# A change to a kernel

A Trainium2 kernel in Tile for eight cores. Each change is traced through the code before it is run; then its result is given, and at the end why.

## The inputs

From the reference program:

~~~python
D_MODEL = 1024
BATCH = 1
SEQ = 1024
DEPTH = 1
CHUNK = 64
Q_BLOCK = 128
PLE_DIM = 256
GLA_HEADS = 4
GLA_DK = D_MODEL // 8
GLA_DV = D_MODEL // 4
GLA_LOWRANK = 16
GLA_TAU = 16.0
SB_HEADS = 8
SB_DH = D_MODEL // 8
GLA_QK = GLA_HEADS * GLA_DK
GLA_V = GLA_HEADS * GLA_DV
SB_W = SB_HEADS * SB_DH
EPS = 1e-6
kernel_name = "hybrid_gla_stickbreak_gated_block"
_drawn_inputs = setup_float32
def setup_float32(seed: int = 0) -> dict:
    key = jax.random.key(0)
    ks = jax.random.split(key, 16)
    d_in = _d_in()
    f32 = jnp.float32
    def nrm(k, shape, fan_in):
        return jax.random.normal(k, shape, f32) * (fan_in ** -0.5)
    def gain(k, shape):
        return 1.0 + 0.05 * jax.random.normal(k, shape, f32)
    return {
        "x": jax.random.normal(ks[0], (BATCH, SEQ, D_MODEL), f32),
        "p": jax.random.normal(ks[1], (DEPTH, BATCH, SEQ, PLE_DIM), f32),
        "g_mix": gain(ks[2], (DEPTH, D_MODEL)),
        "w_in": nrm(ks[3], (DEPTH, D_MODEL, d_in), D_MODEL),
        "w_alpha": nrm(ks[4], (DEPTH, GLA_LOWRANK, GLA_QK), GLA_LOWRANK),
        "b_alpha": 0.5 + 0.1 * jax.random.normal(ks[5], (DEPTH, GLA_QK), f32),
        "g_gla_out": gain(ks[6], (DEPTH, GLA_HEADS, GLA_DV)),
        "w_out_gla": nrm(ks[7], (DEPTH, GLA_V, D_MODEL), GLA_V),
        "w_out_sb": nrm(ks[8], (DEPTH, SB_W, D_MODEL), SB_W),
        "w_out": nrm(ks[9], (DEPTH, D_MODEL, D_MODEL), D_MODEL),
        "g_ple": gain(ks[10], (DEPTH, D_MODEL)),
        "w_ple_gate": nrm(ks[11], (DEPTH, D_MODEL, D_MODEL), D_MODEL),
        "w_ple": nrm(ks[12], (DEPTH, PLE_DIM, D_MODEL), PLE_DIM),
        "g_final": gain(ks[13], (D_MODEL,)),
    }
def setup_float32(seed=0):
    import zlib
    import numpy as np
    out = dict(_drawn_inputs(seed))
    spreads = {}
    factors = {'b_alpha': 4.586, 'g_gla_out': 3.976, 'g_ple': 20.903}
    for name, (base, spread) in spreads.items():
        noise = np.random.default_rng([zlib.crc32(name.encode()), seed]).standard_normal(out[name].shape)
        drawn = base * np.exp(spread * noise) if base else spread * noise
        out[name] = __import__('jax').numpy.asarray(drawn.astype(out[name].dtype))
    for name, factor in factors.items():
        out[name] = (out[name] * factor).astype(out[name].dtype)
    return out
def setup_inputs():
    return {k: jnp.asarray(v).astype(jnp.bfloat16) for k, v in setup_float32(0).items()}
~~~

## The kernel

This version passes the check below. Parts that the changes do not touch are left out, as marked.

~~~python
import numpy as np
import concourse.bass as bass
import concourse.tile as tile
from concourse import libnrt, mybir
from concourse.masks import make_identity
from concourse.kernels.custom_comms.mesh import (
    tile_mesh_allgather_device,
    tile_mesh_alltoall_device,
)
BF = mybir.dt.bfloat16
F16 = mybir.dt.float16
F32 = mybir.dt.float32
ACTF = mybir.ActivationFunctionType
ALU = mybir.AluOpType
GROUPS = [list(range(8))]
EPS = 1e-6
OFF_QA, OFF_KA, OFF_VA, OFF_LR, OFF_GA = 0, 512, 1024, 2048, 2064
OFF_QB, OFF_KB, OFF_VB, OFF_GB, OFF_M = 3088, 4112, 5136, 6160, 7184
def input_shard_spec():
    pair = ("core_a", "core_b")
    return {
        "w_alpha": (None, None, pair),
        "b_alpha": (None, pair),
        "g_gla_out": (None, pair, None),
    }
def kernel(tc, ins, outs):
# ... lines 27 to 36 left out
    with ExitStack() as st:
        cp = st.enter_context(tc.sbuf_pool(name="const", bufs=1))
        wp = st.enter_context(tc.sbuf_pool(name="wts", bufs=1))
        big = st.enter_context(tc.sbuf_pool(name="big", bufs=1))
        KB = 1024
        RX, RM, RH, RW, RT = 0, 16 * KB, 48 * KB, 64 * KB, 86 * KB
        RB = 94 * KB
# ... lines 44 to 46 left out
        pz = st.enter_context(tc.psum_pool(name="pz", bufs=4))
        po = st.enter_context(tc.psum_pool(name="po", bufs=1))
        xt = []
        def xload(i):
            t = big.tile([128, 1024], BF, name=f"xt{i}", offset=RX + i * 2 * KB)
            nc.sync.dma_start(out=t[:], in_=x_d[i * 128:(i + 1) * 128, :])
            xt.append(t)
        wnext = [RW]
        def wload(off, n, name):
            t = big.tile([128, 8, n], BF, name=name, offset=wnext[0])
            wnext[0] += 16 * n
            nc.sync.dma_start(out=t[:], in_=w_in[:, :, bass.ds(off, n)])
            return t
        hT = big.tile([128, 8, 1024], BF, name="hT", offset=RH)
        pm = cp.tile([8, 128], BF, name="pm")
        prow = cp.tile([11, 128], BF, name="prow")
# ... lines 63 to 80 left out
        wva = big.tile([128, 8, 272], BF, name="wva", offset=wnext[0])
# ... lines 82 to 84 left out
        wal = wp.tile([16, 128], BF, name="wal")
        nc.sync.dma_start(out=wal[:], in_=ins["w_alpha"][0])
        wka = wload(OFF_KA + head * 128, 128, "wka")
        wqa = wload(OFF_QA + head * 128, 128, "wqa")
        x_own = sp.tile([128, 1024], BF, name="x_own")
        p_own = sp.tile([128, 256], BF, name="p_own")
# ... lines 91 to 93 left out
        flag_t = nc.inline_tensor(np.tile(np.array([[0.0], [1.0]], np.float32), (4, 128)).reshape(8, 128), name="flagtab")
        flag = cp.tile([128, 1], F32, name="flag")
        nc.sync.dma_start(out=flag[:], in_=flag_t[bass.ds(pid, 1), :].rearrange("o p -> p o"))
        wm = big.tile([128, 8, 2048], BF, name="wm", offset=RM)
        nc.sync.dma_start(out=wm[:], in_=w_in[:, :, OFF_M:OFF_M + 2048])
        def wfull(key, name, k=8, off=None, later=None):
            t = wp.tile([128, k, 1024], BF, name=name) if off is None else big.tile([128, k, 1024], BF, name=name, offset=off)
            i = nc.sync.dma_start(out=t[:], in_=ins[key][0].rearrange("(k p) c -> p k c", p=128))
            if later is not None:
                tc.add_manual_dep(i.ins, later.ins.name, mybir.DependencyInfo(mybir.DependencyClass.Sync, mybir.DependencyReason.DATA),
                                  reason="exchange before weights")
            return t
        wpl = wfull("w_ple", "wpl", 2)
        wos = wfull("w_out_sb", "wos")
        gfin = cp.tile([128, 1024], BF, name="gfin")
        nc.sync.dma_start(out=gfin[:], in_=ins["g_final"][:].unsqueeze(0).to_broadcast([128, 1024]))
        ident = cp.tile([128, 128], BF, name="ident")
        make_identity(nc, ident[:])
        ones = cp.tile([128, 128], BF, name="ones")
        nc.gpsimd.memset(ones[:], 1.0)
        mhalf = cp.tile([128, 1], F32, name="mhalf")
        nc.gpsimd.memset(mhalf[:], -0.5)
        nc.scalar.preload_act_table_set("silu_and_others")
        def rows_to_cols(rows, n, name):
            pt = pz.tile([128, 8, 128], BF, name="pt", tag="z")
            nc.tensor.transpose(pt[:, 0, 0:(n + 1) // 2 * 2][:, 0:n], rows[:], ident[0:n, 0:n])
            c = cp.tile([128, n], F32, name=name)
            nc.vector.tensor_copy(out=c[:], in_=pt[:, 0, 0:n])
            return c
        NOSYNC = mybir.DependencyInfo(mybir.DependencyClass.NoSync, mybir.DependencyReason.DATA)
        def after(inst, *prev):
            for q in prev:
                tc.add_manual_dep(inst.ins, q.ins.name, NOSYNC, reason="activation table order")
            return inst
        silu_insts, sp_insts, exp_insts, pre = [], [], [], []
        def act_sp(**kw):
            sp_insts.append(after(nc.scalar.activation(func=ACTF.Softplus, **kw), pre[0]))
        def act_el(**kw):
            i = after(nc.scalar.activation(**kw), pre[1])
            exp_insts.append(i)
            return i
        hTo = sp.tile([128, 8, 128], BF, name="hTo")
        ssx = cp.tile([128, 8], F32, name="ssx")
        rsn = cp.tile([128, 8], F32, name="rsn")
        rsB = sp.tile([128, 1024], F32, name="rsB")
        def tr_tile(i):
            pt = pz.tile([128, 8, 128], BF, name="pt", tag="z")
            for k in range(8):
                nc.tensor.transpose(pt[:, k, :], xt[i][:, k * 128:(k + 1) * 128], ident[:])
            return pt
        def gain_hT(hf):
            for k in range(8):
                h = hT[:, k, hf * 512:(hf + 1) * 512]
                nc.vector.tensor_scalar(out=h, in0=h, scalar1=gm[:, k:k + 1], scalar2=None, op0=ALU.mult)
        def sumsq_tile(i):
            junk = sb.tile([128, 1024], BF, name="junk", bufs=1)
            nc.scalar.activation(out=junk[:], in_=xt[i][:], func=ACTF.Square, accum_out=ssx[:, i:i + 1])
        def rs_diag(hf):
# ... lines 152 to 154 left out
            rhi = cp.tile([128, 4], BF, name=f"rhi{hf}")
            nc.gpsimd.tensor_copy(out=rhi[:], in_=rsn[:, sl])
            rlo = cp.tile([128, 4], BF, name=f"rlo{hf}")
            nc.gpsimd.tensor_tensor(out=rlo[:], in0=rsn[:, sl], in1=rhi[:], op=ALU.subtract)
            dg = sb.tile([128, 2, 4, 128], BF, name="dg", tag="dgh", bufs=1)
# ... lines 160 to 163 left out
        def rs_row(hf, dg, scalar):
            ps = po.tile([128, 512], F32, name="oT")
            for part in range(2):
                nc.tensor.matmul(ps[:], lhsT=ones[:], rhs=dg[:, part].rearrange("p a b -> p (a b)"), start=(part == 0), stop=(part == 1))
            if scalar:
                nc.scalar.copy(out=rsB[:, hf * 512:(hf + 1) * 512], in_=ps[:])
            else:
                nc.vector.tensor_copy(out=rsB[:, hf * 512:(hf + 1) * 512], in_=ps[:])
        def projT(w, col, m, src, lo, n=512, z=False):
            ps = pz.tile([128, 512], F32, name="z", tag="z") if z else pacc.tile([128, 512], F32, name="acc")
            for k in range(8):
                nc.tensor.matmul(ps[:m, :n], lhsT=w[:, k, col:col + m], rhs=src[:, k, lo:lo + n],
                                 start=(k == 0), stop=(k == 7))
            return ps
        xoff = [RX]
        def xtmp(name):
            t = big.tile([128, 512], F32, name=name, offset=xoff[0])
            xoff[0] += 2 * KB
            return t
        def silu_from(ps, rsb, name):
            g = xtmp(name + "_g")
            nc.vector.tensor_tensor(out=g[:], in0=ps, in1=rsb, op=ALU.mult)
            r = sp.tile([128, 512], BF, name=name)
            silu_insts.append(nc.scalar.activation(out=r[:], in_=g[:], func=ACTF.Silu))
            return r
        scale = 128.0 ** -0.5
        sgb, sga = [], []
        qTb = sp.tile([128, 1024], BF, name="qTb")
        kTb = sp.tile([128, 1024], BF, name="kTb")
        def sb_gate(hf, ps):
            sgb.append(silu_from(ps[:], rsB[:, hf * 512:(hf + 1) * 512], f"sgb{hf}"))
        def sb_k(hf, ps):
            sl = slice(hf * 512, (hf + 1) * 512)
            nc.vector.tensor_tensor(out=kTb[:, sl], in0=ps[:], in1=rsB[:, sl], op=ALU.mult)
        def sb_q(hf, ps):
            sl = slice(hf * 512, (hf + 1) * 512)
            nc.vector.scalar_tensor_tensor(out=qTb[:, sl], in0=ps[:], scalar=scale, in1=rsB[:, sl], op0=ALU.mult, op1=ALU.mult)
        ntri = cp.tile([128, 128], F16, name="ntri")
        nc.gpsimd.memset(ntri[:], -1.0)
        nc.gpsimd.affine_select(out=ntri[:], in_=ntri[:], compare_op=ALU.is_gt, fill=0.0, base=0,
                                pattern=[[-1, 128]], channel_multiplier=1)
        nones = cp.tile([128, 128], F16, name="nones")
        nc.gpsimd.memset(nones[:], -1.0)
        m01 = cp.tile([128, 128], F16, name="m01")
        nc.gpsimd.memset(m01[:], 1.0)
        nc.gpsimd.affine_select(out=m01[:], in_=m01[:], compare_op=ALU.is_gt, fill=0.0, base=0,
                                pattern=[[1, 128]], channel_multiplier=-1)
        mpast = cp.tile([128, 4, 128], mybir.dt.int8, name="mpast")
        mfut = cp.tile([128, 4, 128], mybir.dt.int8, name="mfut")
        tm = sb.tile([128, 4, 128], BF, name="tm", tag="q2", bufs=2)
        nc.gpsimd.memset(tm[:], 1.0)
        nc.gpsimd.affine_select(out=tm[:], in_=tm[:], compare_op=ALU.is_ge, fill=0.0, base=0,
                                pattern=[[0, 4], [1, 128]], channel_multiplier=-1)
        nc.gpsimd.memset(tm[0:64, :, 64:128], 0.0)
        nc.gpsimd.tensor_copy(out=mpast[:], in_=tm[:])
        tm2 = sb.tile([128, 4, 128], BF, name="tm2", tag="q2", bufs=2)
        nc.gpsimd.memset(tm2[:], 1.0)
        nc.gpsimd.affine_select(out=tm2[:], in_=tm2[:], compare_op=ALU.is_gt, fill=0.0, base=0,
                                pattern=[[0, 4], [-1, 128]], channel_multiplier=1)
        nc.gpsimd.memset(tm2[64:128, :, 0:64], 0.0)
        nc.gpsimd.tensor_copy(out=mfut[:], in_=tm2[:])
        rmask = cp.tile([128, 8, 64], BF, name="rmask")
        nc.gpsimd.memset(rmask[:], 1.0)
        nc.gpsimd.memset(rmask[:, :, 0:1], 0.0)
        epsb = cp.tile([128, 1], F32, name="epsb")
        nc.gpsimd.memset(epsb[:], EPS)
        warm = big.tile([128, 512], BF, name="warm", offset=RB)
        nc.vector.memset(warm[:], 0.0)
        def warm_up(n):
            ps = po.tile([128, 512], F32, name="oT")
            for _ in range(n):
                nc.tensor.matmul(ps[:], lhsT=warm[:, 0:128], rhs=warm[:], start=True, stop=True)
        hTh = big.tile([128, 8, 512], BF, name="hTh", offset=RT)
        rsBh = sp.tile([128, 512], F32, name="rsBh")
        rsnh = cp.tile([128, 4], F32, name="rsnh")
        st_all = sp.tile([128, 8, 256], BF, name="st_all")
        rso = cp.tile([128, 128], F32, name="rso")
# ... lines 241 to 289 left out
        vb = sp.tile([128, 8, 128], BF, name="vb")
        sendB = sp.tile([128, 8, 128], BF, name="sendB")
        sendA = sp.tile([128, 8, 128], BF, name="sendA")
        va = sp.tile([128, 4, 256], BF, name="va")
        lrN = cp.tile([128, 4, 16], BF, name="lrN")
        nbal = cp.tile([128, 1], F32, name="nbal")
        nc.gpsimd.tensor_scalar(out=nbal[:], in0=bal, scalar1=-1.0, scalar2=None, op0=ALU.mult)
        attn = sp.tile([128, 4, 128], BF, name="attn")
        nc.gpsimd.memset(attn[:], 0.0)
        sm = big.tile([128, 4, 512], BF, name="sm", offset=RW + 8 * KB)
        def acc():
            return pacc.tile([128, 512], F32, name="acc")
        def zt():
            return pz.tile([128, 512], F32, name="z", tag="z")
        def v_proj(b, ps):
            for k in range(8):
                nc.tensor.matmul(ps[:, 0:272], lhsT=hTh[:, k, b * 128:(b + 1) * 128], rhs=wva[:, k, :], start=(k == 0), stop=(k == 7))
            nc.vector.tensor_scalar(out=lrN[:, b, :], in0=ps[:, 256:272], scalar1=rsnh[:, b:b + 1], scalar2=None, op0=ALU.mult)
            nc.vector.tensor_scalar(out=va[:, b, :], in0=ps[:, 0:256], scalar1=rsnh[:, b:b + 1], scalar2=None, op0=ALU.mult)
        def sb_v(b2):
            ps = acc()
            for bb in range(4):
                b = b2 * 4 + bb
                for k in range(8):
                    nc.tensor.matmul(ps[:, bb * 128:(bb + 1) * 128], lhsT=hT[:, k, b * 128:(b + 1) * 128],
                                     rhs=wvb[:, k, :], start=(k == 0 and bb == 0), stop=(k == 7), skip_group_check=True)
            nc.vector.tensor_tensor(out=vb[:, b2 * 4:b2 * 4 + 4, :], in0=ps[:].rearrange("p (a b) -> p a b", b=128),
                                    in1=rsn[:, b2 * 4:b2 * 4 + 4].unsqueeze(2).to_broadcast([128, 4, 128]), op=ALU.mult)
        def block(g, j):
            t0 = max(512 * g, 128 * j)
            return t0, 512 * (g + 1) - t0, t0 - 512 * g, 128 * j >= 512 * g
        Ls, Ms, zs = {}, {}, {}
        moff = {}
        off = RW
        for g, j in [(1, j) for j in range(8)] + [(0, 0), (0, 2)]:
            moff[g, j] = off
            off += 2 * block(g, j)[1]
        moff[0, 1], moff[0, 3] = RX + 2 * KB, RX + 2 * KB + 768
        def sb_z(*blocks):
            for g, j in blocks:
                t0, n, _, _ = block(g, j)
                z = zs[g, j] = zt()
                nc.tensor.matmul(z[:, :n], lhsT=kTb[:, j * 128:(j + 1) * 128], rhs=qTb[:, t0:t0 + n], start=True, stop=True,
                                 skip_group_check=True)
        def sb_L(*blocks):
            for g, j in blocks:
                t0, n, o0, diag = block(g, j)
                L = Ls[g, j] = sp.tile([128, n], F16, name=f"L{g}_{j}")
                act_sp(out=L[:], in_=zs[g, j][:, :n])
                if diag:
                    nc.vector.tensor_tensor(out=L[:, 0:128], in0=L[:, 0:128], in1=m01[:], op=ALU.mult)
        def sb_M(*blocks):
            for g, j in blocks:
                n = block(g, j)[1]
                M = Ms[g, j] = big.tile([128, n], F16, name=f"M{g}_{j}", offset=moff[g, j])
                act_sp(out=M[:], in_=zs[g, j][:, :n], scale=-1.0)
        def sb_LM(*blocks):
            for b in blocks:
                sb_L(b)
                sb_M(b)
        laccs = {}
        loff = [RT]
        def sb_lacc(*blocks):
            for g, j in blocks:
                t0, n, o0, diag = block(g, j)
                a = big.tile([128, n], F16, name=f"la{g}_{j}", offset=loff[0])
                loff[0] += 2 * n
                L = Ls[g, j]
                if (g, j + 1) not in laccs:
                    nc.vector.tensor_copy(out=a[:], in_=L[:])
                else:
                    p = laccs[g, j + 1]
                    m = p.shape[1]
                    nc.vector.tensor_tensor(out=a[:, n - m:n], in0=p[:], in1=L[:, n - m:n], op=ALU.add)
                    if n > m:
                        nc.vector.tensor_copy(out=a[:, 0:n - m], in_=L[:, 0:n - m])
                laccs[g, j] = a
        order = [(0, j) for j in range(3, -1, -1)] + [(1, j) for j in range(7, -1, -1)]
        cs_, betas, ws, oTs = {}, {}, {}, {}
        def sb_cum(g, j):
            n = block(g, j)[1]
            c = cs_[g, j] = zt()
            nc.tensor.matmul(c[:, :n], lhsT=ntri[:], rhs=Ls[g, j][:], start=True, stop=True, skip_group_check=True)
            if (g, j + 1) in laccs:
                p = laccs[g, j + 1]
                m = p.shape[1]
                nc.tensor.matmul(c[:, n - m:n], lhsT=nones[:], rhs=p[:], start=False, stop=True, skip_group_check=True)
        def sb_beta(i):
            g, j = order[i]
            n, diag = block(g, j)[1], block(g, j)[3]
            b = betas[g, j] = big.tile([128, 512], BF, name=f"beta{g}_{j}", offset=RW + 12 * KB + (i % 4) * KB)
            act_el(out=b[:, :n], in_=Ms[g, j][:], func=ACTF.Exp, scale=-1.0)
            if diag:
                nc.gpsimd.affine_select(out=b[:, 0:128], in_=b[:, 0:128], compare_op=ALU.is_gt, fill=0.0, base=0,
                                        pattern=[[1, 128]], channel_multiplier=-1)
        def sb_exp(i):
            g, j = order[i]
            n = block(g, j)[1]
            w = ws[g, j] = sb.tile([128, 512], BF, name="w", tag="w", bufs=4)
            act_el(out=w[:, :n], in_=cs_[g, j][:, :n], func=ACTF.Exp)
        def sb_w(i):
            g, j = order[i]
            n = block(g, j)[1]
            w = ws[g, j]
            nc.vector.tensor_tensor(out=w[:, :n], in0=w[:, :n], in1=betas[g, j][:, :n], op=ALU.mult)
        def sb_pv(i):
            g, j = order[i]
            t0, n, o0, diag = block(g, j)
            if g not in oTs:
                oTs[g] = po.tile([128, 512], F32, name="oT")
            nc.tensor.matmul(oTs[g][:, o0:o0 + n], lhsT=vb[:, j, :], rhs=ws[g, j][:, :n], start=(j == 4 * g + 3), stop=(j == 0),
                             skip_group_check=True)
        def sb_out(g):
            nc.vector.tensor_tensor(out=sendB[:, :, g * 64:64 + g * 64], in0=oTs[g][:].rearrange("p (s t) -> p s t", t=64),
                                    in1=sgb[g][:].rearrange("p (s t) -> p s t", t=64), op=ALU.mult)
        def blocksT(ps, js, w, act, fresh, first=0):
            for i, j in enumerate(js):
                for k in range(8):
                    nc.tensor.matmul(ps[:, (first + i) * 128:(first + i + 1) * 128], lhsT=w(k, j), rhs=act(k),
                                     start=(fresh and i == 0 and k == 0), stop=(k == 7), skip_group_check=True)
        def m_part(q, ps, js):
            blocksT(ps, js, lambda k, j: wm[:, k, (4 * q + j) * 128:(4 * q + j + 1) * 128], lambda k: hTo[:, k, :], js[0] == 0, js[0])
        def m_out(q, ps):
            nc.vector.tensor_tensor(out=sm[:, q, :].rearrange("p (j t) -> p j t", j=4), in0=ps[:].rearrange("p (j t) -> p j t", j=4),
                                    in1=rso[:].unsqueeze(1).to_broadcast([128, 4, 128]), op=ALU.mult)
        def proj_part(ps, w, ks):
            for k in ks:
                nc.tensor.matmul(ps[:], lhsT=w[:, k, :], rhs=hTh[:, k, :], start=(k == 0), stop=(k == 7))
        kd = sp.tile([128, 512], BF, name="kd")
        ki = sp.tile([128, 512], BF, name="ki")
        ke = sp.tile([128, 8, 64], BF, name="ke")
        qd = sp.tile([128, 512], BF, name="qd")
        qi = sp.tile([128, 512], BF, name="qi")
        qD = sp.tile([128, 8, 64], BF, name="qD")
        keT = sp.tile([128, 2, 4, 128], BF, name="keT")
        nc.gpsimd.memset(keT[:], 0.0)
        Sb = sp.tile([128, 9, 256], BF, name="Sb")
        st_mine = sp.tile([128, 256], BF, name="st_mine")
        recvB = big.tile([128, 8, 128], BF, name="recvB", offset=RB)
        recvA = big.tile([128, 8, 128], BF, name="recvA", offset=RB + 2 * KB)
        s8 = sp.tile([128, 256], BF, name="s8")
        pT = sp.tile([128, 2, 128], BF, name="pT")
        ple = big.tile([128, 1024], BF, name="ple", offset=RW + 20 * KB)
        eb = sp.tile([128, 8, 64], F32, name="eb")
        enb = sp.tile([128, 8, 64], F32, name="enb")
        eb2 = eb[:].rearrange("p a b -> p (a b)")
        enb2 = enb[:].rearrange("p a b -> p (a b)")
        ctot = cp.tile([128, 8], F32, name="ctot")
        cinc = cp.tile([128, 9], F32, name="cinc")
        nc.gpsimd.memset(cinc[:, 0:1], 0.0)
        onesf = cp.tile([128, 8], F32, name="onesf")
        nc.gpsimd.memset(onesf[:], 1.0)
        dpre = cp.tile([128, 8], F32, name="dpre")
        with tc.manual_schedule(engines={mybir.EngineType.PE, mybir.EngineType.Activation, mybir.EngineType.DVE}):
            v_proj(0, acc())
            sb_z((0, 3), (0, 2))
            v_proj(1, acc())
            sb_LM((0, 3), (0, 2))
            sb_z((0, 1), (0, 0))
            v_proj(2, acc())
            sb_LM((0, 1), (0, 0))
            v_proj(3, acc())
            sb_z((1, 7), (1, 6))
            ptl = pz.tile([128, 8, 128], BF, name="pt", tag="z")
            for b in range(4):
                nc.tensor.transpose(ptl[0:16, b, :], lrN[:, b, :], ident[:])
            lrT = big.tile([16, 512], BF, name="lrT", offset=RX + 14 * KB)
            nc.vector.tensor_copy(out=lrT[:], in_=ptl[0:16, 0:4, :].rearrange("p a b -> p (a b)"))
            sb_LM((1, 7))
            kps = acc()
            proj_part(kps, wka, range(0, 3))
            ups = acc()
            nc.tensor.matmul(ups[:], lhsT=wal[:], rhs=lrT[:], start=True, stop=True)
            sb_LM((1, 6))
            xoff[0] = RX
            spt = xtmp("spt")
            act_sp(out=spt[:], in_=ups[:], scale=-1.0, bias=nbal[:])
            sb_z((1, 5))
            proj_part(kps, wka, range(3, 6))
            sb_z((1, 4))
            proj_part(kps, wka, range(6, 8))
            cs = big.tile([128, 8, 64], F32, name="cs", offset=RX + 8 * KB)
            cs2 = cs[:].rearrange("p a b -> p (a b)")
            nc.vector.tensor_tensor_scan(out=cs2, data0=rmask[:].rearrange("p a b -> p (a b)"), data1=spt[:],
                                         initial=0.0, op0=ALU.mult, op1=ALU.add)
            nc.vector.tensor_copy(out=ctot[:], in_=cs[:, :, 63])
            nc.vector.tensor_tensor_scan(out=cinc[:, 1:9], data0=onesf[:], data1=ctot[:], initial=0.0,
                                         op0=ALU.mult, op1=ALU.add)
            kn = big.tile([128, 512], F32, name="kn", offset=RX + 10 * KB)
            nc.vector.tensor_tensor(out=kn[:], in0=kps[:], in1=rsBh[:], op=ALU.mult)
            sb_LM((1, 5), (1, 4))
            qps = acc()
            proj_part(qps, wqa, range(0, 3))
            sb_z((1, 3))
            proj_part(qps, wqa, range(3, 7))
            sb_z((1, 2))
            proj_part(qps, wqa, range(7, 8))
            qn = big.tile([128, 512], F32, name="qn", offset=RX + 12 * KB)
            nc.vector.scalar_tensor_tensor(out=qn[:], in0=qps[:], scalar=scale, in1=rsBh[:], op0=ALU.mult, op1=ALU.mult)
            sb_LM((1, 3))
            sb_lacc((0, 3), (0, 2), (0, 1), (1, 7), (1, 6), (1, 5), (1, 4))
            sb_z((1, 1), (1, 0))
            sb_LM((1, 2))
            sb_v(0)
            sb_lacc((1, 3))
            sb_LM((1, 1), (1, 0))
            sb_lacc((1, 2))
            sb_v(1)
            sb_lacc((1, 1))
            pre.append(after(nc.scalar.preload_act_table_set("natural_log_exp_and_others"), *sp_insts))
            act_el(out=enb2, in_=cs2, func=ACTF.Exp, scale=1.0 / 16)
            act_el(out=eb2, in_=cs2, func=ACTF.Exp, scale=-1.0 / 16)
            act_el(out=dpre[:], in_=cinc[:, 0:8], func=ACTF.Exp, scale=-1.0 / 16)
            ps2 = acc()
            m_part(2, ps2, [0, 1, 2, 3])
            for i in range(4):
                sb_cum(*order[i])
            nc.vector.tensor_tensor(out=kd[:], in0=kn[:], in1=enb2, op=ALU.mult)
            nc.vector.tensor_tensor(out=ke[:], in0=kd[:].rearrange("p (a b) -> p a b", b=64),
                                    in1=eb[:, :, 63:64].to_broadcast([128, 8, 64]), op=ALU.mult)
            ke2 = ke[:].rearrange("p a b -> p (a b)")
            ptk = po.tile([128, 4, 128], BF, name="ptk", tag="oT")
            for b in range(4):
                nc.tensor.transpose(ptk[:, b, :], ke2[:, b * 128:(b + 1) * 128], ident[:])
            for cc in range(2):
                nc.vector.tensor_copy(out=keT[cc * 64:(cc + 1) * 64, cc], in_=ptk[cc * 64:(cc + 1) * 64])
            for i in range(2):
                sb_beta(i)
                sb_exp(i)
            sb_w(0)
            sb_w(1)
            m_out(2, ps2)
            kvs = {}
            def state_kv(c2):
                kvs[c2] = acc()
                for cc in range(2):
                    nc.tensor.matmul(kvs[c2][:, cc * 256:(cc + 1) * 256], lhsT=keT[:, cc, c2, :], rhs=va[:, c2, :],
                                     start=True, stop=True, skip_group_check=True)
            Sf = [None]
            def state(n):
                kv = kvs[n // 2][:, (n % 2) * 256:(n % 2) * 256 + 256]
                Sn = sb.tile([128, 256], F32, name="Sn", bufs=4)
                if n == 0:
                    nc.vector.tensor_copy(out=Sn[:], in_=kv)
                else:
                    nc.vector.scalar_tensor_tensor(out=Sn[:], in0=Sf[0][:], scalar=eb[:, n, 63:64], in1=kv, op0=ALU.mult, op1=ALU.add)
                nc.gpsimd.tensor_copy(out=Sb[:, n + 1, :], in_=Sn[:])
                Sf[0] = Sn
            state_kv(0)
            state_kv(1)
            ps3 = None
            for i in range(2, 14):
                if i < 12:
                    sb_beta(i)
                    sb_exp(i)
                if i < 6:
                    state(2 * i - 4)
                    state(2 * i - 3)
                    if i < 4:
                        state_kv(i)
                if i == 5:
                    nc.gpsimd.tensor_copy(out=st_mine[:], in_=Sb[:, 8, :])
                    nc.gpsimd.tensor_tensor(out=ki[:], in0=kn[:], in1=eb2, op=ALU.mult)
                    nc.gpsimd.tensor_tensor(out=qi[:], in0=qn[:], in1=enb2, op=ALU.mult)
                if i + 2 < 12:
                    sb_cum(*order[i + 2])
                if i in (3, 5, 7, 9):
                    if ps3 is None:
                        ps3 = acc()
                    m_part(3, ps3, [(i - 3) // 2])
                sb_pv(i - 2)
                if i - 2 == 3:
                    sb_out(0)
                if i < 12:
                    sb_w(i)
                if i == 6:
                    nc.vector.tensor_tensor(out=qd[:], in0=qn[:], in1=eb2, op=ALU.mult)
                    nc.gpsimd.tensor_tensor(out=qD[:], in0=qd[:].rearrange("p (a b) -> p a b", b=64),
                                            in1=dpre[:].unsqueeze(2).to_broadcast([128, 8, 64]), op=ALU.mult)
                if i in (9, 10):
                    kk, qq, mk = (kd, qd, mpast) if i == 9 else (ki, qi, mfut)
                    pp = acc()
                    for b in range(4):
                        nc.tensor.matmul(pp[:, b * 128:(b + 1) * 128], lhsT=kk[:, b * 128:(b + 1) * 128],
                                         rhs=qq[:, b * 128:(b + 1) * 128], start=True, stop=True, skip_group_check=True)
                    nc.vector.copy_predicated(out=attn[:].rearrange("p a b -> p (a b)"),
                                              mask=mk[:].rearrange("p a b -> p (a b)"), data=pp[:])
            sb_out(1)
        tile_mesh_allgather_device(tc, st_all[:], st_mine[:], "R p f -> S p R f", replica_groups=GROUPS)
        tile_mesh_alltoall_device(tc, recvB[:], sendB[:], replica_groups=GROUPS)
        with tc.manual_schedule(engines={mybir.EngineType.PE, mybir.EngineType.Activation, mybir.EngineType.DVE}):
            m_out(3, ps3)
            os_ = []
            for b in range(2):
                o = acc()
                os_.append(o)
                for blk in range(4):
                    nc.tensor.matmul(o[:, blk * 128:(blk + 1) * 128], lhsT=va[:, blk, b * 128:(b + 1) * 128],
                                     rhs=attn[:, blk, :], start=(blk == 0), stop=False, skip_group_check=True)
                for n in range(1, 8):
                    nc.tensor.matmul(o[:, n * 64:(n + 1) * 64], lhsT=Sb[:, n, b * 128:(b + 1) * 128],
                                     rhs=qd[:, n * 64:(n + 1) * 64], start=False, stop=False, skip_group_check=True)
            s8_inst = nc.vector.tensor_scalar(out=s8[:].unsqueeze(1), in0=st_all[:, bass.ds((vpid // 2) * 2, 1), :], scalar1=flag[:], scalar2=None, op0=ALU.mult)
            ops = []
            sq = []
            for b in range(2):
# ... lines 596 to 598 left out
                q2 = sb.tile([128, 512], BF, name="q2", bufs=2)
                nc.scalar.activation(out=q2[:], in_=o[:], func=ACTF.Square)
                of = sb.tile([128, 512], F32, name="of", tag="t32", bufs=3)
                nc.vector.scalar_tensor_tensor(out=of[:], in0=o[:], scalar=gg[:, b:b + 1], in1=sga[b][:], op0=ALU.mult, op1=ALU.mult)
                ops.append(of)
                sq.append(q2)
            ps0 = zt()
            m_part(0, ps0, [0, 1, 2, 3])
            m_out(0, ps0)
            ssp = acc()
            for b in range(2):
                nc.tensor.matmul(ssp[:], lhsT=ones[:], rhs=sq[b][:], start=(b == 0), stop=(b == 1))
            rsg = sb.tile([128, 512], F32, name="rsg", tag="t32", bufs=3)
            act_el(out=rsg[:], in_=ssp[:], func=ACTF.Ln, scale=1.0 / 256, bias=epsb[:])
            act_el(out=rsg[:], in_=rsg[:], func=ACTF.Exp, scale=-0.5)
            pt = pz.tile([128, 8, 128], BF, name="pt", tag="z")
            for k in range(2):
                nc.tensor.transpose(pt[:, k, :], p_own[:, k * 128:(k + 1) * 128], ident[:])
            nc.vector.tensor_copy(out=pT[:], in_=pt[:, 0:2, :])
            ps1 = zt()
            m_part(1, ps1, [0, 1, 2, 3])
            for b in range(2):
                nc.vector.tensor_tensor(out=sendA[:, :, b * 64:(b + 1) * 64], in0=ops[b][:].rearrange("p (s t) -> p s t", t=64),
                                        in1=rsg[:].rearrange("p (s t) -> p s t", t=64), op=ALU.mult)
            m_out(1, ps1)
            for hf in range(2):
                ps = acc()
                for k in range(2):
                    nc.tensor.matmul(ps[:], lhsT=pT[:, k, :], rhs=wpl[:, k, hf * 512:(hf + 1) * 512], start=(k == 0), stop=(k == 1))
                nc.vector.tensor_copy(out=ple[:, hf * 512:(hf + 1) * 512], in_=ps[:])
        tile_mesh_alltoall_device(tc, recvA[:], sendA[:], replica_groups=GROUPS)
        rA = big.tile([128, 4, 2, 2, 64], BF, name="rA", offset=RT)
        for a in range(2):
            rA_inst = nc.gpsimd.tensor_copy(out=rA[:, :, :, a, :],
                                  in_=recvA[:].rearrange("p (h a) f -> p h a f", a=2)[:, :, a, :].rearrange("p h (b t) -> p h b t", b=2))
        wo = wfull("w_out", "wo", off=RH)
        wog = wfull("w_out_gla", "wog", off=RX, later=s8_inst)
        wpg = wfull("w_ple_gate", "wpg", off=RM, later=rA_inst)
        for q in (2, 3, 0, 1):
            after(nc.scalar.activation(out=sm[:, q, :], in_=sm[:, q, :], func=ACTF.Sigmoid), *exp_insts)
        mgT = big.tile([128, 8, 128], BF, name="mgT", offset=RW + 14 * KB)
        uT = big.tile([128, 8, 128], BF, name="uT", offset=RW + 18 * KB)
        t2s = []
        for hf in range(2):
            pb = pacc.tile([128, 512], F32, name="acc")
            blocksT(pb, range(4), lambda k, j: wos[:, k, (4 * hf + j) * 128:(4 * hf + j + 1) * 128], lambda k: recvB[:, k, :], True)
            t2 = big.tile([128, 512], F32, name=f"t2{hf}", offset=RW + (4 + 2 * hf) * KB)
# ... lines 646 to 648 left out
        def banks():
            return [pz.tile([128, 512], F32, name="z", tag="z") for _ in range(2)]
        def quarter(ps, q):
            return ps[q][:, 0:256] if len(ps) == 4 else ps[q % 2][:, (q // 2) * 256:(q // 2) * 256 + 256]
        def mm(ps, q, ks, lhs, w, fresh):
            for k in ks:
                nc.tensor.matmul(quarter(ps, q), lhsT=lhs(k), rhs=w[:, k, qs[q]],
                                 start=(fresh and k == 0 and q < (4 if len(ps) == 4 else 2)), stop=(k == 7), skip_group_check=True)
        def transpose_q(dst, src, q, gain):
            pt = pacc.tile([128, 2, 128], BF, name="ptq", tag="acc")
            for k in range(2):
                nc.tensor.transpose(pt[:, k, :], src[:, (q * 2 + k) * 128:(q * 2 + k + 1) * 128], ident[:])
            nc.vector.tensor_tensor(out=dst[:, q * 2:q * 2 + 2, :], in0=pt[:],
                                    in1=gain[:, q * 2:q * 2 + 2].unsqueeze(2).to_broadcast([128, 2, 128]), op=ALU.mult)
        def chained(ps, srcT, src, w, gain, fresh, done):
            L = lambda k: srcT[:, k, :]
            for q in range(4):
                mm(ps, q, (0, 1), L, w, fresh)
            if src is not None:
                transpose_q(srcT, src, 2, gain)
            for q in range(4):
# ... lines 670 to 693 left out
        xb = big.tile([128, 1024], BF, name="xb", offset=RW + 16 * KB)
        x2 = big.tile([128, 1024], F32, name="x2", offset=RW + 4 * KB)
        x2g = big.tile([128, 1024], F32, name="x2g", offset=RW)
        yo = big.tile([128, 1024], BF, name="yo", offset=RT + 6 * KB)
        s1 = cp.tile([128, 3], F32, name="s1")
        nc.gpsimd.memset(s1[:, 2:3], EPS)
        s2 = cp.tile([128, 4], F32, name="s2")
        junkv = sb.tile([128, 1024], BF, name="junkv", tag="dgh", bufs=1)
        def sumsq(src, acc):
            junk = sb.tile([128, 1024], BF, name="junk", bufs=1)
            nc.scalar.activation(out=junk[:, 0:256], in_=src, func=ACTF.Square, scale=1.0 / 32, accum_out=acc)
        def rsqrt4(parts, name):
            t = cp.tile([128, 1], F32, name=name)
            nc.vector.tensor_reduce(out=t[:], in_=parts[:], op=ALU.add, axis=mybir.AxisListType.X)
            nc.gpsimd.tensor_tensor(out=t[:], in0=t[:], in1=mhalf[:], op=ALU.pow)
            return t
        def to_x1(q, src):
            nc.tensor.matmul(quarter(x1, q), lhsT=ident[:], rhs=src, start=False, stop=True, skip_group_check=True)
        def x1_done(q):
            nc.vector.tensor_tensor(out=xb[:, qs[q]], in0=quarter(x1, q), in1=x_own[:, qs[q]], op=ALU.add)
            if q == 3:
                for b in range(2):
                    junk = sb.tile([128, 1024], BF, name="junk", bufs=1)
                    nc.scalar.activation(out=junk[:, 0:512], in_=xb[:, b * 512:(b + 1) * 512], func=ACTF.Square, scale=1.0 / 32,
                                         accum_out=s1[:, b:b + 1])
            if q >= 2:
                transpose_q(uT, xb, q - 2, gple)
            if q == 3:
                to_x1(0, x_own[:, qs[0]])
                to_x1(2, x_own[:, qs[2]])
        with tc.manual_schedule(engines={mybir.EngineType.PE}):
            pa = banks()
            for q in range(4):
# ... lines 727 to 729 left out
                t1 = sb.tile([128, 256], F32, name="t1", bufs=2)
# ... lines 731 to 734 left out
            pg = banks() + [po.tile([128, 512], F32, name="oT"), pacc.tile([128, 512], F32, name="acc")]
# ... lines 736 to 738 left out
            def gate_done(q):
                es[q] = big.tile([128, 256], BF, name=f"e{q}", offset=RW + 8 * KB + q * 512)
                gd[q] = big.tile([128, 256], BF, name=f"gd{q}", offset=RW + 10 * KB + q * 512)
                nc.scalar.activation(out=es[q][:], in_=quarter(pg, q), func=ACTF.Sigmoid, scale=rs1[:])
# ... lines 743 to 746 left out
            def gated(q):
                nc.vector.tensor_tensor(out=gd[q][:], in0=es[q][:], in1=ple[:, qs[q]], op=ALU.mult)
            def added(q):
                nc.vector.tensor_tensor(out=x2[:, qs[q]], in0=gd[q][:], in1=quarter(x1, q), op=ALU.add)
            def gained(q, eng):
                eng.tensor_tensor(out=x2g[:, qs[q]], in0=x2[:, qs[q]], in1=gfin[:, qs[q]], op=ALU.mult)
# ... lines 753 to 772 left out
        yall = big.tile([128, 8, 1024], BF, name="yall", offset=RM + 16 * KB)
        o4 = out[0].rearrange("(a r j) d -> a j r d", a=2, j=64)
        NP, RP = 8, 16
# ... lines 776 to 800 left out
~~~

## The check

Each version is built for the chip and then run in the instruction-level simulator with its race detector on. The run must end, and the outputs must be finite and agree with the reference within bounds. A version can fail by a data race, a semaphore race, a deadlock, NaN or inf, wrong values, a read of memory that it has not written, or a refusal by the build. The simulator fills memory that was never written with NaN and refuses most reads of bytes that still belong to an earlier tile. Tile gives a tile its slot at its first write; tiles of one tag take their slots in the order in which the code first writes them, while other ready work may be reordered; a deadlock over slots is found when the kernel is built.

## Change 1, to the kernel above

~~~diff
--- before.py
+++ after.py
@@ -204,10 +204,6 @@
                                 pattern=[[-1, 128]], channel_multiplier=1)
         nones = cp.tile([128, 128], F16, name="nones")
         nc.gpsimd.memset(nones[:], -1.0)
-        m01 = cp.tile([128, 128], F16, name="m01")
-        nc.gpsimd.memset(m01[:], 1.0)
-        nc.gpsimd.affine_select(out=m01[:], in_=m01[:], compare_op=ALU.is_gt, fill=0.0, base=0,
-                                pattern=[[1, 128]], channel_multiplier=-1)
         mpast = cp.tile([128, 4, 128], mybir.dt.int8, name="mpast")
         mfut = cp.tile([128, 4, 128], mybir.dt.int8, name="mfut")
         tm = sb.tile([128, 4, 128], BF, name="tm", tag="q2", bufs=2)
@@ -337,23 +333,28 @@
                 L = Ls[g, j] = sp.tile([128, n], F16, name=f"L{g}_{j}")
                 act_sp(out=L[:], in_=zs[g, j][:, :n])
                 if diag:
-                    nc.vector.tensor_tensor(out=L[:, 0:128], in0=L[:, 0:128], in1=m01[:], op=ALU.mult)
+                    nc.gpsimd.affine_select(out=L[:, 0:128], in_=L[:, 0:128], compare_op=ALU.is_gt, fill=0.0, base=0,
+                                            pattern=[[1, 128]], channel_multiplier=-1)
         def sb_M(*blocks):
             for g, j in blocks:
-                n = block(g, j)[1]
+                n, diag = block(g, j)[1], block(g, j)[3]
                 M = Ms[g, j] = big.tile([128, n], F16, name=f"M{g}_{j}", offset=moff[g, j])
                 act_sp(out=M[:], in_=zs[g, j][:, :n], scale=-1.0)
+                if diag:
+                    nc.gpsimd.affine_select(out=M[:, 0:128], in_=M[:, 0:128], compare_op=ALU.is_gt, fill=60000.0, base=0,
+                                            pattern=[[1, 128]], channel_multiplier=-1)
         def sb_LM(*blocks):
             for b in blocks:
                 sb_L(b)
                 sb_M(b)
         laccs = {}
-        loff = [RT]
+        laoff = {(0, 3): RW + 8 * KB + 512, (0, 2): RW + 8 * KB + 768, (0, 1): RW + 9 * KB + 256,
+                 (1, 7): RX + 4 * KB, (1, 6): RX + 4 * KB + 256, (1, 5): RX + 4 * KB + 768, (1, 4): RX + 5 * KB + 512,
+                 (1, 3): RX + 6 * KB + 512, (1, 2): RT, (1, 1): RT + KB}
         def sb_lacc(*blocks):
             for g, j in blocks:
                 t0, n, o0, diag = block(g, j)
-                a = big.tile([128, n], F16, name=f"la{g}_{j}", offset=loff[0])
-                loff[0] += 2 * n
+                a = big.tile([128, n], F16, name=f"la{g}_{j}", offset=laoff[g, j])
                 L = Ls[g, j]
                 if (g, j + 1) not in laccs:
                     nc.vector.tensor_copy(out=a[:], in_=L[:])
@@ -376,12 +377,9 @@
                 nc.tensor.matmul(c[:, n - m:n], lhsT=nones[:], rhs=p[:], start=False, stop=True, skip_group_check=True)
         def sb_beta(i):
             g, j = order[i]
-            n, diag = block(g, j)[1], block(g, j)[3]
+            n = block(g, j)[1]
             b = betas[g, j] = big.tile([128, 512], BF, name=f"beta{g}_{j}", offset=RW + 12 * KB + (i % 4) * KB)
             act_el(out=b[:, :n], in_=Ms[g, j][:], func=ACTF.Exp, scale=-1.0)
-            if diag:
-                nc.gpsimd.affine_select(out=b[:, 0:128], in_=b[:, 0:128], compare_op=ALU.is_gt, fill=0.0, base=0,
-                                        pattern=[[1, 128]], channel_multiplier=-1)
         def sb_exp(i):
             g, j = order[i]
             n = block(g, j)[1]
@@ -448,26 +446,34 @@
             sb_z((0, 1), (0, 0))
             v_proj(2, acc())
             sb_LM((0, 1), (0, 0))
+            sb_z((1, 7), (1, 6))
+            sb_lacc((0, 3))
             v_proj(3, acc())
-            sb_z((1, 7), (1, 6))
-            ptl = pz.tile([128, 8, 128], BF, name="pt", tag="z")
+            sb_z((1, 5))
+            sb_LM((1, 7), (1, 6))
+            ptl = po.tile([128, 8, 128], BF, name="ptl", tag="oT")
             for b in range(4):
                 nc.tensor.transpose(ptl[0:16, b, :], lrN[:, b, :], ident[:])
             lrT = big.tile([16, 512], BF, name="lrT", offset=RX + 14 * KB)
             nc.vector.tensor_copy(out=lrT[:], in_=ptl[0:16, 0:4, :].rearrange("p a b -> p (a b)"))
-            sb_LM((1, 7))
+            sb_z((1, 4))
             kps = acc()
-            proj_part(kps, wka, range(0, 3))
+            proj_part(kps, wka, range(0, 2))
+            sb_z((1, 3))
             ups = acc()
             nc.tensor.matmul(ups[:], lhsT=wal[:], rhs=lrT[:], start=True, stop=True)
-            sb_LM((1, 6))
+            sb_lacc((0, 2), (0, 1))
+            sb_LM((1, 5))
+            proj_part(kps, wka, range(2, 4))
+            sb_z((1, 2))
             xoff[0] = RX
             spt = xtmp("spt")
             act_sp(out=spt[:], in_=ups[:], scale=-1.0, bias=nbal[:])
-            sb_z((1, 5))
-            proj_part(kps, wka, range(3, 6))
-            sb_z((1, 4))
+            sb_LM((1, 4))
+            proj_part(kps, wka, range(4, 6))
+            sb_z((1, 1))
             proj_part(kps, wka, range(6, 8))
+            sb_lacc((1, 7), (1, 6), (1, 5))
             cs = big.tile([128, 8, 64], F32, name="cs", offset=RX + 8 * KB)
             cs2 = cs[:].rearrange("p a b -> p (a b)")
             nc.vector.tensor_tensor_scan(out=cs2, data0=rmask[:].rearrange("p a b -> p (a b)"), data1=spt[:],
@@ -477,48 +483,40 @@
                                          op0=ALU.mult, op1=ALU.add)
             kn = big.tile([128, 512], F32, name="kn", offset=RX + 10 * KB)
             nc.vector.tensor_tensor(out=kn[:], in0=kps[:], in1=rsBh[:], op=ALU.mult)
-            sb_LM((1, 5), (1, 4))
+            sb_LM((1, 3))
             qps = acc()
-            proj_part(qps, wqa, range(0, 3))
-            sb_z((1, 3))
-            proj_part(qps, wqa, range(3, 7))
-            sb_z((1, 2))
-            proj_part(qps, wqa, range(7, 8))
+            proj_part(qps, wqa, range(0, 2))
+            sb_z((1, 0))
+            proj_part(qps, wqa, range(2, 8))
+            sb_lacc((1, 4))
+            sb_LM((1, 2))
             qn = big.tile([128, 512], F32, name="qn", offset=RX + 12 * KB)
+            sb_lacc((1, 3))
             nc.vector.scalar_tensor_tensor(out=qn[:], in0=qps[:], scalar=scale, in1=rsBh[:], op0=ALU.mult, op1=ALU.mult)
-            sb_LM((1, 3))
-            sb_lacc((0, 3), (0, 2), (0, 1), (1, 7), (1, 6), (1, 5), (1, 4))
-            sb_z((1, 1), (1, 0))
-            sb_LM((1, 2))
+            sb_LM((1, 1), (1, 0))
+            sb_lacc((1, 2), (1, 1))
             sb_v(0)
-            sb_lacc((1, 3))
-            sb_LM((1, 1), (1, 0))
-            sb_lacc((1, 2))
-            sb_v(1)
-            sb_lacc((1, 1))
             pre.append(after(nc.scalar.preload_act_table_set("natural_log_exp_and_others"), *sp_insts))
             act_el(out=enb2, in_=cs2, func=ACTF.Exp, scale=1.0 / 16)
             act_el(out=eb2, in_=cs2, func=ACTF.Exp, scale=-1.0 / 16)
             act_el(out=dpre[:], in_=cinc[:, 0:8], func=ACTF.Exp, scale=-1.0 / 16)
-            ps2 = acc()
-            m_part(2, ps2, [0, 1, 2, 3])
             for i in range(4):
                 sb_cum(*order[i])
             nc.vector.tensor_tensor(out=kd[:], in0=kn[:], in1=enb2, op=ALU.mult)
             nc.vector.tensor_tensor(out=ke[:], in0=kd[:].rearrange("p (a b) -> p a b", b=64),
                                     in1=eb[:, :, 63:64].to_broadcast([128, 8, 64]), op=ALU.mult)
             ke2 = ke[:].rearrange("p a b -> p (a b)")
+            for i in range(2):
+                sb_beta(i)
+                sb_exp(i)
+            sb_w(0)
+            sb_w(1)
+            sb_v(1)
             ptk = po.tile([128, 4, 128], BF, name="ptk", tag="oT")
             for b in range(4):
                 nc.tensor.transpose(ptk[:, b, :], ke2[:, b * 128:(b + 1) * 128], ident[:])
             for cc in range(2):
                 nc.vector.tensor_copy(out=keT[cc * 64:(cc + 1) * 64, cc], in_=ptk[cc * 64:(cc + 1) * 64])
-            for i in range(2):
-                sb_beta(i)
-                sb_exp(i)
-            sb_w(0)
-            sb_w(1)
-            m_out(2, ps2)
             kvs = {}
             def state_kv(c2):
                 kvs[c2] = acc()
@@ -528,6 +526,9 @@
             Sf = [None]
             def state(n):
                 kv = kvs[n // 2][:, (n % 2) * 256:(n % 2) * 256 + 256]
+                if n == 7:
+                    nc.vector.scalar_tensor_tensor(out=st_mine[:], in0=Sf[0][:], scalar=eb[:, n, 63:64], in1=kv, op0=ALU.mult, op1=ALU.add)
+                    return
                 Sn = sb.tile([128, 256], F32, name="Sn", bufs=4)
                 if n == 0:
                     nc.vector.tensor_copy(out=Sn[:], in_=kv)
@@ -535,39 +536,32 @@
                     nc.vector.scalar_tensor_tensor(out=Sn[:], in0=Sf[0][:], scalar=eb[:, n, 63:64], in1=kv, op0=ALU.mult, op1=ALU.add)
                 nc.gpsimd.tensor_copy(out=Sb[:, n + 1, :], in_=Sn[:])
                 Sf[0] = Sn
-            state_kv(0)
-            state_kv(1)
-            ps3 = None
             for i in range(2, 14):
                 if i < 12:
                     sb_beta(i)
                     sb_exp(i)
-                if i < 6:
-                    state(2 * i - 4)
-                    state(2 * i - 3)
-                    if i < 4:
-                        state_kv(i)
-                if i == 5:
-                    nc.gpsimd.tensor_copy(out=st_mine[:], in_=Sb[:, 8, :])
-                    nc.gpsimd.tensor_tensor(out=ki[:], in0=kn[:], in1=eb2, op=ALU.mult)
-                    nc.gpsimd.tensor_tensor(out=qi[:], in0=qn[:], in1=enb2, op=ALU.mult)
                 if i + 2 < 12:
                     sb_cum(*order[i + 2])
-                if i in (3, 5, 7, 9):
-                    if ps3 is None:
-                        ps3 = acc()
-                    m_part(3, ps3, [(i - 3) // 2])
+                if i in (2, 3, 4, 5):
+                    state_kv(i - 2)
                 sb_pv(i - 2)
+                if i < 12:
+                    sb_w(i)
+                if i in (3, 4, 5, 6):
+                    state(2 * i - 6)
+                    state(2 * i - 5)
                 if i - 2 == 3:
                     sb_out(0)
-                if i < 12:
-                    sb_w(i)
-                if i == 6:
+                if i == 3:
+                    nc.gpsimd.tensor_tensor(out=ki[:], in0=kn[:], in1=eb2, op=ALU.mult)
+                if i == 5:
+                    nc.gpsimd.tensor_tensor(out=qi[:], in0=qn[:], in1=enb2, op=ALU.mult)
+                if i == 7:
                     nc.vector.tensor_tensor(out=qd[:], in0=qn[:], in1=eb2, op=ALU.mult)
                     nc.gpsimd.tensor_tensor(out=qD[:], in0=qd[:].rearrange("p (a b) -> p a b", b=64),
                                             in1=dpre[:].unsqueeze(2).to_broadcast([128, 8, 64]), op=ALU.mult)
-                if i in (9, 10):
-                    kk, qq, mk = (kd, qd, mpast) if i == 9 else (ki, qi, mfut)
+                if i in (10, 11):
+                    kk, qq, mk = (kd, qd, mpast) if i == 10 else (ki, qi, mfut)
                     pp = acc()
                     for b in range(4):
                         nc.tensor.matmul(pp[:, b * 128:(b + 1) * 128], lhsT=kk[:, b * 128:(b + 1) * 128],
@@ -578,7 +572,6 @@
         tile_mesh_allgather_device(tc, st_all[:], st_mine[:], "R p f -> S p R f", replica_groups=GROUPS)
         tile_mesh_alltoall_device(tc, recvB[:], sendB[:], replica_groups=GROUPS)
         with tc.manual_schedule(engines={mybir.EngineType.PE, mybir.EngineType.Activation, mybir.EngineType.DVE}):
-            m_out(3, ps3)
             os_ = []
             for b in range(2):
                 o = acc()
@@ -589,6 +582,10 @@
                 for n in range(1, 8):
                     nc.tensor.matmul(o[:, n * 64:(n + 1) * 64], lhsT=Sb[:, n, b * 128:(b + 1) * 128],
                                      rhs=qd[:, n * 64:(n + 1) * 64], start=False, stop=False, skip_group_check=True)
+            for q in (2, 3):
+                ps = zt()
+                m_part(q, ps, [0, 1, 2, 3])
+                m_out(q, ps)
             s8_inst = nc.vector.tensor_scalar(out=s8[:].unsqueeze(1), in0=st_all[:, bass.ds((vpid // 2) * 2, 1), :], scalar1=flag[:], scalar2=None, op0=ALU.mult)
             ops = []
             sq = []
@@ -631,8 +628,8 @@
         for a in range(2):
             rA_inst = nc.gpsimd.tensor_copy(out=rA[:, :, :, a, :],
                                   in_=recvA[:].rearrange("p (h a) f -> p h a f", a=2)[:, :, a, :].rearrange("p h (b t) -> p h b t", b=2))
-        wo = wfull("w_out", "wo", off=RH)
-        wog = wfull("w_out_gla", "wog", off=RX, later=s8_inst)
+        wog = wfull("w_out_gla", "wog", off=RH)
+        wo = wfull("w_out", "wo", off=RX, later=s8_inst)
         wpg = wfull("w_ple_gate", "wpg", off=RM, later=rA_inst)
         for q in (2, 3, 0, 1):
             after(nc.scalar.activation(out=sm[:, q, :], in_=sm[:, q, :], func=ACTF.Sigmoid), *exp_insts)
~~~

### Trace

1. The diff, hunk by hunk:
- `m01` is removed.
- `sb_L` masks with a GpSimd `affine_select` instead of a VectorE multiply. `sb_M` gains an `affine_select` with fill 60000.0, and `sb_beta` loses its mask.
- The `la` tiles move from a run at `RT` to a table `laoff` in the RW, RX and RT regions.
- The first scheduled block is reordered: `sb_z`, `sb_LM`, `sb_lacc`, `proj_part`. `ptl` goes from pool `pz` tag `z` to `po` tag `oT`.
- `sb_v`, `ptk`, `state_kv` and `state` move later. `state(7)` writes `st_mine` directly. `ki`, `qi`, `qd` and `pp` shift.
- `m_part` for q = 2, 3 and `m_out(2)` move to the second block, where `m_out(3)` already stood, and both q take `zt()`.
- `wog` and `wo` swap RH and RX.

2. Masks. Does the new masking give the old values? `L[:, 0:128]` is kept where column minus partition is above 0, and becomes 0 elsewhere; `m01` had the same pattern, so the product was the same. For M, beta is `Exp` with `scale=-1.0`, so 60000 gives exp(-60000), which is 0 in fp32. In fp16, 60000 is 1875 times 32, representable and below 65504. `Ms` is read only by `sb_beta`. `diag` holds for all (0,j) and for (1,4..7), in both functions alike. The operands are SBUF, so GpSimd may touch them. No printed line still names `m01`. Values agree.

3. `laoff` bytes. Sizes are 2n with n = 128, 256, 384 for (0,3), (0,2), (0,1): RW+8704..8960, 8960..9472, 9472..10240. The M tiles from RW take 256+512+768+1024×5 = 6656 bytes, then 1024 for (0,0) and 512 for (0,2), ending at 8192. No overlap. In RX: (1,7) 4096..4352, (1,6) ..4864, (1,5) ..5632, (1,4) ..6656, (1,3) ..7680. `spt` has 0..2048, M(0,1) and M(0,3) have 2048..3072, `cs` starts at 8192, `kn` at 10240, `qn` at 12288, `lrT` at 14336. Disjoint. (1,2) and (1,1) use RT..RT+2048, inside the old place of `hTh`.

4. Who owned those bytes before, and can the takeover deadlock? At RX+4 KB stood the third and fourth `xtmp` tiles of `silu_from`, whose reads are the Silu activations ahead of the Softplus chain. At RT, `hTh` is last read by `proj_part(qps, wqa, range(2, 8))`; `sb_lacc((1, 2), (1, 1))` is issued later on VectorE, and nothing that PE needs before that read waits on it.

5. At RW+8.5..10 KB a weight lay, and its load is partly left out. If it were `wvb`, `sb_lacc((0, 3))` would wait for `sb_v(1)`, which follows `sb_cum`, which reads that `la`: a cycle. A `wka` there would make a cycle too, through `lrN`. The passing code writes M over RW..RW+8 KB before `sb_v(1)`, and PE's `sb_cum` could not precede those M's z releases, so `wvb` is not below 8 KB. Three weights of 2 KB and a 256-column gate weight of 4 KB, all used before the block, would fill exactly 10 KB, and the table ends exactly at 10240. A `wva` there would only make `la(0,3)` wait for `v_proj(3)` on PE, which needs nothing after that copy. The left-out load order decides this; printed lines favour a safe layout without proving it.

6. `sm` covers RW+8..12 KB and so overlaps la(0,*). Its first write is now `m_out(2)` in the second block; the last readers of la(0,*) are among the four first `sb_cum` calls, long before. es and gd come later still. Closed by the moved `m_out`.

7. The four z slots, PE order: z03 z02 z01 z00 z17 z16 z15 z14 z13 z12 z11 z10, then c(0,3) and on. z17 and z16 need LM(0,3) and LM(0,2), which are first on ScalarE. z15 needs LM(0,1); z14 needs LM(0,0). z13 needs LM(1,7), issued before. z12 needs LM(1,6). z11 needs LM(1,5), ahead of `spt`. z10 needs LM(1,4), behind `spt`, which waits for `ups`; PE issues the `ups` matmul before z12. The four first cums need LM(1,3) to LM(1,0), none of which waits for PE work after z10. Since `ptl` left tag z, nothing else sits in this sequence. No cycle.

8. `ups` needs `lrT`, hence `ptl`, hence `lrN` from VectorE, where `sb_lacc((0, 3))` precedes `v_proj(3)`. That copy needs only L(0,3), from ScalarE and GpSimd. `ptl` is one bank of bf16 (8×128×2 = 2048 bytes), a transpose in the input dtype; 16 rows and four blocks are written and the same read. The `oT` slot then goes to `ptk`, released by the `keT` copies, then `oTs[0]`, released by `sb_out(0)`, then `oTs[1]`.

9. Every `la` before its use: `sb_lacc` takes (0,3); (0,2),(0,1); (1,7),(1,6),(1,5); (1,4); (1,3); (1,2),(1,1). Each finds its predecessor in `laccs` and its L already issued: LM(1,5) before the third call, LM(1,4) before the fourth, LM(1,3) before the fifth. `sb_cum(0,2)` finds la(0,3).

10. The loop. i=2: exp(2), cum(order[4]) into the slot freed by exp(0), `state_kv(0)`, `sb_pv(0)` after `ptk` is free; vb[3] came from `sb_v(0)`. i=3: `state(0)`, `state(1)` from kvs[0]. i=5: `sb_pv(3)`, `sb_w(5)`, `state(4)`, `state(5)`, `sb_out(0)`. i=6: `sb_pv(4)` waits for that `sb_out(0)`, whose VectorE predecessors need exp(5), so cum(5) from i=3, and kvs[2] from i=4: all earlier on PE. `state(6)` and `state(7)` run here. i=13: `sb_pv(11)`. The `w` tag: exp(4) needs `sb_pv(0)`, issued at i=2. beta(4) replaces beta(0), read by `sb_w(0)` before the loop. At most about two kv tiles live, so the acc tag is not tighter than with `ps2`/`ps3`, whose removal frees a tile.

11. `state(7)` writes `st_mine` from fp32 with a bf16 rounding, as the old route through `Sb[:, 8, :]` did. Is Sb[8] still read? Printed reads use `range(1, 8)`; lines 596 to 598 are left out. Only kv is a PSUM input, satisfying the Trainium skill's limit of one PSUM tensor input per VectorE instruction.

12. `sb_beta(0)` and `sb_beta(1)` now precede `sb_v(1)`. If `wvb` lies at 12 to 14 KB, ScalarE waits for PE's `sb_v(1)`, whose PE predecessors are `sb_v(0)` and four cums, none needing beta. But VectorE `sb_w(0)` precedes the `vb` drain of `sb_v(1)`; the matmuls need only a free acc tile, and `qps` and `kps` are drained earlier. No cycle under the tile counts that fit eight banks.

13. `qd` at i=7, `qi` at 5, `ki` at 3 precede `pp` at 10 and 11. In the second block, z tiles go ps(2), ps(3), ps0, pt, ps1, drained by VectorE in the same order. `m_out(2)` and `m_out(3)` do not wait for the gather, and `s8` follows them.

14. `wog` at RH waits for the readers of `hT`; `wo` at RX for kn, qn, la, M and for `s8_inst`. Each is 8×1024×2 = 16 KiB, and both regions are 16 KiB. Consumers go by name; `chained` is partly left out.

15. No fault is found. The riskiest new access is la(0,3) at RW+8704, where the left-out load order matters; `(0, 1): RW + 9 * KB + 256` ending at 10240 fits a weight consumed before the block. Should it fail, a slot deadlock at build comes first. The forecast is a pass.

Verdict before the run: it passes the check (chance of passing: 82 in 100).

### Result

The version passed the check.

## Why change 1 passed

A near version deadlocked:

~~~text
concourse.bass_interp.DeadlockException: Deadlock detected!
Tile la0_3_557 (needed by I-558, InstTensorCopy from kernel.py::359) is waiting for a slot of tag 'offset=88064 bytes=256 bufs=1 align_bytes=32' of pool 'big' (bufs=1); live tiles on the bytes of that tag's free slots: hTh_221.
Tile wog_1148 (needed by I-1149, InstDMACopy from kernel.py::101) is waiting for a slot of tag 'offset=49152 bytes=16384 bufs=1 align_bytes=32' of pool 'big' (bufs=1); all of that tag's slots are held by hT_122.
If the tiles on a line above must be live at the same time, raise bufs= for their tag or give some of them another tag.
[cut]
~~~

From that version to this one:

~~~diff
--- before.py
+++ after.py
@@ -349,10 +349,11 @@
                 sb_M(b)
         laccs = {}
-        loff = [RT]
+        laoff = {(0, 3): RW + 8 * KB + 512, (0, 2): RW + 8 * KB + 768, (0, 1): RW + 9 * KB + 256,
+                 (1, 7): RX + 4 * KB, (1, 6): RX + 4 * KB + 256, (1, 5): RX + 4 * KB + 768, (1, 4): RX + 5 * KB + 512,
+                 (1, 3): RX + 6 * KB + 512, (1, 2): RT, (1, 1): RT + KB}
         def sb_lacc(*blocks):
             for g, j in blocks:
                 t0, n, o0, diag = block(g, j)
-                a = big.tile([128, n], F16, name=f"la{g}_{j}", offset=loff[0])
-                loff[0] += 2 * n
+                a = big.tile([128, n], F16, name=f"la{g}_{j}", offset=laoff[g, j])
                 L = Ls[g, j]
                 if (g, j + 1) not in laccs:
~~~

The easiest break is the slot of `la0_3`. `sb_lacc((0, 3))` now stands before `v_proj(3, acc())`, and VectorE keeps the written order inside `tc.manual_schedule`.

The rule comes from the message: a tile at a fixed offset waits while a live tile holds those bytes.

The near version put the first `la` at `loff = [RT]`, which is 86 × 1024 = 88064. The message names that offset, 256 bytes, and `hTh_221` as live. `hTh` stays live until its last reader, the `wqa` `proj_part`.

The printed order closes the cycle. The copy into `la0_3` heads VectorE. The drain of `v_proj(3)` that writes `lrN` stands behind it. PE's `ptl` transposes need `lrN` and stand before the `kps` and `qps` projections, so `hTh` is never released. The line about `wog` waiting for `hT_122` is likely a consequence, since `sb_v` comes later still.

`laoff` moves (0,3) to `RW + 8 * KB + 512`. Only (1,2), at `RT`, and (1,1), at `RT + KB`, stay in the bytes of `hTh`, and their call follows the `qn` instruction, which needs the finished `qps`, the last read of `hTh`. In the kernel before change 1 the first `sb_lacc` also followed `qn`, which protected `RT` there.

On a chip. No chip run of this version is shown, and a pass in the simulator leaves that open.

The trace in hindsight. The forecast was right. Step 4 closed the `RT` bytes for (1,2) and (1,1); steps 3 and 5 took up the new offset of (0,3).

Step 8, "That copy needs only L(0,3)", is false: it also needs its slot bytes, the kind of wait that the near version's message shows. Step 9, "Each finds its predecessor", is false: of ten `la` tiles, (0,3) and (1,7) have none and start by `tensor_copy`.

Step 5's "so `wvb` is not below 8 KB" does not follow: in the old order `sb_v(1)` precedes `sb_cum`, and M(1,0) and M(1,1), the last written, sit at RW..RW+2048. Steps 4 and 5 rested on left-out lines for the earlier tiles in RX and RW; the pass settles that these takeovers do not deadlock.

To carry over. When a write to a fixed-offset tile is moved earlier on an engine kept in written order, check that the last reader of the tile formerly on those bytes does not depend on work behind that write.
